# A change to a kernel

A Trainium2 kernel in raw Bass. Each change is traced through the code before it is run; then its result is given, and at the end why.

## The inputs

From the reference program:

~~~python
D_MODEL = 1024
BATCH = 1
SEQ = 512
DEPTH = 1
DEC_BATCH = 8
DEC_SEQ = 4
PAST_LEN = 2048
PAGE_SIZE = 128
HEAD_DIM = 64
ATTN_WIDTH = D_MODEL // 2
ATTN_HEADS = ATTN_WIDTH // HEAD_DIM
SSM_WIDTH = D_MODEL - ATTN_WIDTH
SSM_GROUP_CH = 16
SSM_GROUPS = SSM_WIDTH // SSM_GROUP_CH
SSM_STATE = 64
WINDOWS = (128, 512, 2048)
DILATIONS = (1, 4, 16)
MAX_WINDOW = 2048
N_BUCKETS = 32
MAX_EXACT = 16
BUCKET_MAX_DIST = 2048
N_EXPERT_GROUPS = 4
EXPERTS_PER_GROUP = 4
EXPERT_TOP_K = 2
D_EXPERT = 512
NORM_EPS = 1e-6
DT_MIN = 1e-3
DT_MAX = 1e-1
F32 = jnp.float32
kernel_name = "hymba_dilated_s5_hmoe_step"
~~~

The reference program's inputs, by name, type and shape:

~~~text
x_prompt: float32 [1, 512, 1024]
x_sample: float32 [8, 4, 1024]
c_prompt: float32 [1, 1024]
c_sample: float32 [8, 1024]
cache_k: float32 [1, 8, 2048, 8, 64]
cache_v: float32 [1, 8, 2048, 8, 64]
state_ssm_re: float32 [1, 8, 32, 64]
state_ssm_im: float32 [1, 8, 32, 64]
rel_bias: float32 [32, 8]
ada_w: float32 [1, 1024, 6144]
ada_b: float32 [1, 6144]
norm1_g: float32 [1, 1024]
w_in: float32 [1, 1024, 2048]
ssm_a_re: float32 [1, 32, 64]
ssm_a_im: float32 [1, 32, 64]
ssm_log_dt: float32 [1, 32]
ssm_b_re: float32 [1, 32, 64, 16]
ssm_b_im: float32 [1, 32, 64, 16]
ssm_c_re: float32 [1, 32, 16, 64]
ssm_c_im: float32 [1, 32, 16, 64]
ssm_d: float32 [1, 32, 16]
glu_a: float32 [1, 32, 16, 16]
glu_b: float32 [1, 32, 16, 16]
attn_out_g: float32 [1, 512]
ssm_out_g: float32 [1, 512]
w_out: float32 [1, 1024, 1024]
norm2_g: float32 [1, 1024]
router_g_w: float32 [1, 1024, 4]
router_g_b: float32 [1, 4]
router_e_w: float32 [1, 4, 1024, 4]
router_e_b: float32 [1, 4, 4]
w_gate: float32 [1, 4, 4, 1024, 512]
w_up: float32 [1, 4, 4, 1024, 512]
w_down: float32 [1, 4, 4, 512, 1024]
final_norm_g: float32 [1024]
~~~

## The kernel

This version passes the check below. Parts that the changes do not touch are left out, as marked.

~~~python
from contextlib import ExitStack
import numpy as np
import concourse.bass as bass
from concourse import mybir
F32 = mybir.dt.float32
U32 = mybir.dt.uint32
I32 = mybir.dt.int32
ALU = mybir.AluOpType
ACT = mybir.ActivationFunctionType
AX = mybir.AxisListType
P = 128
D = 1024
KD = D // P
SEQ = 512
NSEQ, TDEC = 8, 4
NS = NSEQ * TDEC
NTOK = SEQ + NS
TW = [P] * (SEQ // P) + [NS]
NT = len(TW)
QT = SEQ // P
# ... lines 21 to 25 left out
BUCKETS, MAX_EXACT = 32, 16
GRP, GC, ST = 32, 16, 64
STT = GRP * ST // P
CH = 128
NG, EPG = 4, 4
NE = NG * EPG
FE = 512
EPS = 1e-6
EXTRA = 8
NTILE = NE + EXTRA
NEG = -1.0e30
CROWS = [r for r in range(PAST) if r >= PAST - WINDOWS[1] or r % DILATIONS[2] < TDEC]
CK = len(CROWS)
CB = CK // P
DK = CK + NS
SLOT = 4096
# ... lines 42 to 92 left out
    cols, at = {}, 0
# ... lines 94 to 97 left out
    return np.concatenate(list(blocks.values()), axis=1), cols
# ... lines 99 to 112 left out
class Order:
    def __init__(self, eng, sem, base=0):
        self.eng, self.sem, self.n = eng, sem, base
    def __call__(self, ins):
        ins.then_inc(self.sem, 1)
        self.n += 1
        self.eng.wait_ge(self.sem, self.n)
# ... lines 120 to 123 left out
def _build(nc, I, O, ctx):
    B0 = 16512
    def at(name, shape, off, dt=F32):
        assert off % 32 == 0 and B0 + off + 4 * int(np.prod(shape[1:])) <= 229368, name
        return nc.alloc_sbuf_tensor_at(name, shape, dt, offset=B0 + off)
    def sem(name):
        return ctx.enter_context(nc.semaphore(name))
    RING, E, C, SM = 0, 65536, 98304, 98304 + 6656
    HT, QK, V, U = 106496, 123904, 141312, 151552
    TAB, W = 160256, 176640
# ... lines 134 to 138 left out
    ering = [at(f"ering{i}", [P, SLOT], RING + 16384 * i) for i in range(R2)]
# ... lines 140 to 142 left out
    def cst(name, rows=P):
        a, b = CCOL[name]
        return const[0:rows, a:b]
    sm_at = [SM]
    def small(name, cols, rows=P, dt=F32):
# ... lines 148 to 157 left out
    stat = small("stat", 64)
# ... lines 159 to 198 left out
    x2 = at("x2", [P, NT, D], QK)
    mod3P = at("mod3P", [P, 3, D], QK + 20480)
    mod3S = at("mod3S", [NS, 3, D], TAB)
    xt3 = at("xt3", [P, 2, D], W)
    h2 = at("h2", [P, 2, D], W + 8192)
    pt1, pt2 = at("pt1", [P, 2, D], W + 16384), at("pt2", [P, D], W + 24576)
    rw = at("rw", [P, KD, 20], W + 28672)
    rb = at("rb", [1, 20], W + 29312)
    rt_at = [TAB + 12288]
    def rt(name, shape, dt=F32):
        n = int(np.prod(shape[1:])) * 4
        if rt_at[0] <= W < rt_at[0] + n:
            rt_at[0] = W + 29440
        t = at(name, shape, rt_at[0], dt)
        rt_at[0] += (n + 31) // 32 * 32
        return t
    lg = rt("logits", [P, NT, 20])
    g4a, g4b, g4c = [rt(n, [P, NT, 4]) for n in ("g4a", "g4b", "g4c")]
    ghot = rt("ghot", [P, NT, 4])
    gmax, gsum = rt("gmax", [P, NT]), rt("gsum", [P, NT])
    e16 = rt("e16", [P, NT, NE])
    esel, o1, o2 = [rt(n, [P, NT, 4]) for n in ("esel", "o1", "o2")]
    v1, v2, w1, w2 = [rt(n, [P, NT]) for n in ("v1", "v2", "w1", "w2")]
    E1, E2, M = [rt(n, [P, NT, NE]) for n in ("E1", "E2", "M")]
    pos = rt("pos", [P, NT, NE])
    cnt, nx, xb, nx2 = [rt(n, [P, NE]) for n in ("cnt", "nx", "xb", "nx2")]
    slot = rt("slotrow", [P, NT, NE])
    sl = [rt("slot0", [P, NT]), rt("slot1", [P, NT])]
    ms = [rt("inslot0", [P, NT]), rt("inslot1", [P, NT])]
    td = rt("tile_dist", [P, NT, NTILE])
    tt = [rt("tile_tok0", [P, NT, NTILE]), rt("tile_tok1", [P, NT, NTILE])]
    tm = rt("tile_tmp", [P, NT, NTILE])
    slot1h = at("slot1h", [P, 2, NT, P], HT + 8192)
    gidx = rt("gidx", [P, NTILE], U32)
    sidx = rt("sidx", [P, 2, NT], U32)
# ... lines 234 to 239 stand in the diff
    a_s = at("a_s", [P, 2, FE], W + 16384)
    a_t = at("a_t", [P, 2, FE], W + 20480)
# ... lines 242 to 248 stand in the diff
    g_d = nc.dram_tensor("g_d", [HEADS, 640], F32).ap()
    h2_d = nc.dram_tensor("h2_d", [NTOK, D], F32).ap()
    y_d = nc.dram_tensor("y_d", [NTILE * P, D], F32).ap()
    made = {}
    def s(name):
        if name not in made:
            made[name] = sem("s_" + name)
        return made[name]
    rfull = [sem(f"ring_full{i}") for i in range(R1)]
    efull = [sem(f"ering_full{i}") for i in range(R2)]
    s_x = [sem(f"x_full{i}") for i in range(2)]
    s_modst = [sem(f"mod_stored{i}") for i in range(2)]
    s_toep = [sem(f"toep_full{i}") for i in range(2)]
# ... lines 262 to 268 stand in the diff
        eng.wait_ge(rfull[i % R1], 16 * (i // R1 + 1))
    def used(eng, i):
        if i < IT_WIN:
            eng.wait_ge(s("ada"), i + 1)
        elif i < IT_OH:
            it = i - IT_WIN
            if it == 2:
                eng.wait_ge(s("v"), NT)
            else:
                eng.wait_ge(s("z"), 8 * (it + 1 - (it > 2)))
        elif i == IT_OH:
            eng.wait_ge(s("dbp"), 1)
        elif i < IT_WO:
# ... lines 282 to 288 stand in the diff
    @block.sync
    def _(sp):
        for dst, srcd in ((const[:, :], I["const"]), (par[:, :], I["par"]), (cT[:, :, :], I["cT"]),
                          (ctab33[:, :], I["tab33"]), (ohp[:, :], I["oh_prompt"]),
                          (ct[0][:, :, :], I["ct_re"]), (ct[1][:, :, :], I["ct_im"]),
                          (adab[:, :], I["ada_b"]),
                          (ngain[:, 0, :], I["norm1_g"].partition_broadcast(NC)),
                          (ngain[:, 1, :], I["norm2_g"].partition_broadcast(NC))):
            sp.dma_start(dst, srcd).then_inc(s("init"), 16)
        ada_v = I["ada_w"].rearrange("(k p) n -> p k n", p=P)
        win_v = I["w_in"].rearrange("(k p) n -> p k n", p=P)
        wo_v = I["w_out"].rearrange("(k p) n -> p k n", p=P)
        def item(i):
            if i >= R1:
                used(sp, i - R1)
            r = ring[i % R1]
            if i < IT_WIN:
                c = i - IT_ADA
                dst, src = r[:, :].rearrange("p (k n) -> p k n", k=KD), ada_v[:, :, 512 * c:512 * (c + 1)]
            elif i < IT_OH:
                c = i - IT_WIN
                dst, src = r[:, :].rearrange("p (k n) -> p k n", k=KD), win_v[:, :, 512 * c:512 * (c + 1)]
            elif i == IT_OH:
                dst, src = r[0:BUCKETS + 1, 0:TDEC * DK], I["oh_decode"]
            elif i < IT_WO:
                g, m = divmod(i - IT_KV, 8)
                n = 4 * g + m % 4
                dst, src = r[:, 0:4 * CK], I["cache_v" if m >= 4 else "cache_k"][n]
            else:
                c = i - IT_WO
                dst, src = r[:, :].rearrange("p (k n) -> p k n", k=KD), wo_v[:, :, 512 * c:512 * (c + 1)]
            sp.dma_start(dst, src).then_inc(rfull[i % R1], 16)
        def x_tile(j):
            if j >= 2:
                sp.wait_ge(s("h"), j - 1)
            sp.dma_start(xt[0:TW[j], j % 2, :], I["x"][tok(j), :]).then_inc(s_x[j % 2], 16)
        for i in range(8):
            item(i)
        sp.wait_ge(s("tables"), 1)
# ... lines 328 to 331 left out
        for b in range(2):
            sp.wait_ge(s_modst[b], 16 * N_ADA // 2)
        sp.wait_ge(s("btT"), 8)
        sp.dma_start(modP[:, :, :], mod_d[0:1, 0:2 * D].rearrange("a (v n) -> (a v) n", v=2)
                     .partition_broadcast(P)).then_inc(s("modld"), 16)
# ... lines 337 to 343 left out
        sp.wait_ge(s("gluo"), QT + 1)
        sp.wait_ge(s("dOp"), NSEQ)
        sp.wait_ge(s("attS"), 1)
        sp.wait_ge(s("kvst"), 48)
        sp.dma_start(mod3P[:, :, :], mod_d[0:1, 2 * D:5 * D].rearrange("a (v n) -> (a v) n", v=3)
                     .partition_broadcast(P)).then_inc(s("mod3"), 16)
        for t in range(TDEC):
            sp.dma_start(mod3S[t:NS:TDEC, :, :], mod_d[1:NC, 2 * D:5 * D].rearrange("a (v n) -> a v n", v=3))\
              .then_inc(s("mod3"), 16)
        sp.wait_ge(s("attT"), NT)
        sp.wait_ge(s("ssmst"), 48)
        sp.dma_start(rw[:, :, :], I["router_w"]).then_inc(s("mod3"), 16)
        sp.dma_start(rb[:, :], I["router_b"]).then_inc(s("mod3"), 16)
        for j in range(NT):
            if j >= 2:
                sp.wait_ge(s("x2"), j - 1)
            sp.dma_start(xt3[0:TW[j], j % 2, :], I["x"][tok(j), :]).then_inc(s_x3[j % 2], 16)
        done = (s("egate"), s("eup"), s("ey"))
        def expert(e, u):
            for w, (name, k) in enumerate((("w_gate", KD), ("w_up", KD), ("w_down", FE // P))):
                yield (w, ering[3 * u + w][:, :].rearrange("p (k n) -> p k n", k=k),
                       I[name][bass.ds(e, 1)].rearrange("a (k p) n -> p (a k) n", p=P))
        for u in range(2):
            for w, dst, src in expert(u, u):
                m = 3 * u + w
                if m < R1:
                    used(sp, N_ITEMS - R1 + (m - N_ITEMS) % R1)
                if m >= 4:
                    sp.wait_ge(s("yp"), 4 * QT + 1)
                sp.dma_start(dst, src).then_inc(efull[m], 16)
        with sp.Fori(1, NE // 2) as i:
            for u in range(2):
                for w, dst, src in expert(2 * i + u, u):
# ... lines 377 to 388 stand in the diff
            sp.wait_ge(s_fst[b], 16 * ((NT - b + 1) // 2))
    @block.gpsimd
    def _(pool):
        o = Order(pool, s("pool_order"))
# ... lines 393 to 395 left out
        for half in range(2):
            for r in range(4):
                for b, src in enumerate((bbr, bbi)):
                    if half == 0 and r == 0 and b == 0:
                        pool.wait_ge(s("bbar"), 1)
                    rows = slice(64 * half, 64 * half + 64)
                    c0 = 32 * r + GC * half
                    ins = pool.tensor_copy(bpad[b][rows, r::4, c0:c0 + GC], src[rows, r::4, :])
                    o(ins)
        pool.sem_inc(s("bpad"), 1)
        for n, c in enumerate((2, 3, 8, 9)):
# ... lines 407 to 411 left out
        for j in range(NT):
            w = TW[j]
            pool.wait_ge(s("hA"), j + 1)
            sh = modP[:, 0, :] if j < QT else modS[:, 0, :]
# ... lines 416 to 426 left out
        for h in range(HEADS):
            if h >= 2:
                pool.wait_ge(s("S"), QT * (h - 1))
            pool.dma_start(toep[:, h % 2, :], bass.AP(g_d.tensor, 640 * h, [[1, P], [1, SEQ]]))\
                .then_inc(s_toep[h % 2], 16)
        pool.wait_ge(s("pt"), HEADS * QT)
# ... lines 433 to 438 stand in the diff
            o(pool.tensor_copy(qbd[r, :, h // 2, TDEC * h:TDEC * (h + 1)],
                               qkT[r, h // 2, SEQ:NTOK].rearrange("p (n t) -> p n t", t=TDEC)))
        pool.sem_inc(s("qbd"), 1)
# ... lines 442 to 451 left out
        for i in range(16):
# ... lines 453 to 460 left out
            if k == QT - 1:
# ... lines 462 to 475 left out
        pool.dma_start(h0v(gr), I["h0_re"]).then_inc(s("h0"), 16)
        pool.dma_start(h0v(gi), I["h0_im"]).then_inc(s("h0"), 16)
# ... lines 478 to 502 left out
        for j in range(NT):
            w = TW[j]
            m3 = mod3P if j < QT else mod3S
            pool.wait_ge(s("wog"), j + 1)
            pool.wait_ge(s_x3[j % 2], 16 * (j // 2 + 1))
            o(pool.tensor_tensor(pt2[0:w, :], pt1[0:w, j % 2, :], m3[0:w, 0, :], ALU.mult))
            pool.tensor_tensor(x2[0:w, j, :], pt2[0:w, :], xt3[0:w, j % 2, :], ALU.add).then_inc(s("x2"), 1)
            pool.wait_ge(s("hA"), NT + j + 1)
            pool.tensor_tensor(h2[0:w, j % 2, :], h2[0:w, j % 2, :], m3[0:w, 1, :], ALU.add).then_inc(s("h"), 1)
            pool.wait_ge(s("h"), NT + j + 1)
            pool.dma_start(h2_d[tok(j), :], h2[0:w, j % 2, :]).then_inc(s_h2st[j % 2], 16)
# ... lines 514 to 536 stand in the diff
        def f(out, in_, func, **kw):
            return nc.scalar.activation(out, in_, func, **kw)
        act.wait_ge(s("init"), 160)
        f(cE[:, :, :], cT[:, :, :], ACT.Exp, scale=-1.0).then_inc(s("cexp"), 1)
# ... lines 541 to 545 left out
        f(pr[:, 6, :], pr[:, 4, :], ACT.Sin, scale=0.5).then_inc(s("sin"), 1)
        for c in range(N_ADA):
# ... lines 548 to 551 left out
            f(modsb[:, c % 2, :], ps[0:NC, c % 2, :], ACT.Copy, bias=1.0 if scale_row else 0.0)\
# ... lines 553 to 558 left out
            if c == 3:
                for n in range(8):
                    act.wait_ge(s("btT"), n + 1)
                    b, q = n // 4, n % 4
                    f(bt[b][:, 4 * q:4 * q + 4, :], ps[:, 2 + n % 2, :].rearrange("p (a b) -> p a b", a=4), ACT.Copy)\
# ... lines 564 to 566 left out
        for j in range(NT):
            w = TW[j]
            act.wait_ge(s_x[j % 2], 16 * (j // 2 + 1))
            f(ps[0:w, 6:8, :], xt[0:w, j % 2, :].rearrange("p (a b) -> p a b", a=2), ACT.Square,
              accum_out=stat[0:w, j:j + 1]).then_inc(s("sq"), 1)
            act.wait_ge(s("rin"), j + 1)
            f(stat[0:w, 16 + j:17 + j], stat[0:w, 8 + j:9 + j], ACT.Sqrt).then_inc(s("rt"), 1)
# ... lines 574 to 577 left out
        for z in range(12):
            kind, c = divmod(z, 4)
            act.wait_ge(s("z"), 2 * z + 1)
            dst = qkT[:, 4 * kind + c, 0:SEQ] if kind < 2 else uT[:, c, 0:SEQ]
            f(dst, ps[:, z % 2, :], ACT.Copy, scale=DH ** -0.5 if kind == 0 else 1.0).then_inc(s("za"), 1)
# ... lines 583 to 586 left out
        act.dma_start(O["v"][0:SEQ, :].rearrange("(j p) n -> p j n", p=P), vrow[:, 0:QT, :]).then_inc(s("kvst"), 16)
        act.dma_start(O["v"][SEQ:NTOK, :], vrow[0:NS, QT, :]).then_inc(s("kvst"), 16)
        for st in range(HEADS * QT):
# ... lines 590 to 595 left out
            f(Sb[:, st % 2, 0:m], ps[:, st % 2, 0:m], ACT.Exp, bias=stat[:, 26 + st % 2:27 + st % 2],
              accum_out=stat[:, 28 + st % 2:29 + st % 2]).then_inc(s("P"), 1)
# ... lines 598 to 600 left out
            f(PTs[:, st % 2, 0:m], ps[:, 2 + st % 2, 0:m], ACT.Copy).then_inc(s("ptr"), 1)
        def att_norm(j):
            w = TW[j]
            f(ps[0:w, 0, :], att[0:w, j, :], ACT.Square, accum_out=stat[0:w, j:j + 1]).then_inc(s("sq"), 1)
            act.wait_ge(s("rin"), NT + j + 1)
            f(stat[0:w, 16 + j:17 + j], stat[0:w, 8 + j:9 + j], ACT.Sqrt).then_inc(s("rt"), 1)
        act.wait_ge(s("att"), HEADS * QT)
        for j in range(QT):
            att_norm(j)
        def gelu(n, w):
# ... lines 611 to 613 left out
            f(th[:, :, 0:w], y2[:, :, 0:w], ACT.Tanh, scale=float(np.sqrt(2.0 / np.pi))).then_inc(s("gth"), 1)
            act.wait_ge(s("glut"), n + 1)
            f(th[:, :, 0:w], ps[:, 6, 0:4 * w].rearrange("p (a b) -> p a b", a=4), ACT.Tanh, scale=0.25)\
                .then_inc(s("gate"), 1)
        def dec_exp(g):
# ... lines 619 to 623 left out
            f(dPT[:, 4:7, :], ps[:, 3, 0:3 * P].rearrange("p (a b) -> p a b", a=3), ACT.Copy)
            f(dPT[0:NS, 7, :], ps[0:NS, 3, 3 * P:4 * P], ACT.Copy).then_inc(s("dPta"), 1)
# ... lines 626 to 631 left out
        gelu(4, NS)
        act.wait_ge(s("attS"), 1)
        att_norm(QT)
        act.wait_ge(s("ssin"), 1)
# ... lines 636 to 642 stand in the diff
            act.wait_ge(s("x2"), j + 1)
            if j >= 2:
                act.wait_ge(s("hTp"), 2 * (NT + j - 1))
                act.wait_ge(s_h2st[j % 2], 16 * (j // 2))
            f(h2[0:w, j % 2, :], x2[0:w, j, :], ACT.Square,
              accum_out=stat[0:w, j:j + 1]).then_inc(s("sq"), 1)
            act.wait_ge(s("rin"), 2 * NT + j + 1)
            f(stat[0:w, 16 + j:17 + j], stat[0:w, 8 + j:9 + j], ACT.Sqrt).then_inc(s("rt"), 1)
            act.wait_ge(s("hTp"), 2 * (NT + j) + 1)
            f(h2T[:, 0:4, tok(j)], ps[:, 6, 0:4 * w].rearrange("p (a b) -> p a b", a=4), ACT.Copy)\
                .then_inc(s("hTa"), 1)
        act.wait_ge(s("h"), 2 * NT)
        act.wait_ge(s("x2"), NT)
        act.dma_start(mod3P[:, 1, :], mod_d[0:1, 5 * D:6 * D].partition_broadcast(P)).then_inc(s("endld"), 16)
        for t in range(TDEC):
            act.dma_start(mod3S[t:NS:TDEC, 0, :], mod_d[1:NC, 5 * D:6 * D]).then_inc(s("endld"), 16)
        act.dma_start(fgain[:, :], I["final_g"].partition_broadcast(P)).then_inc(s("endld"), 16)
        act.wait_ge(s("gexpin"), 1)
# ... lines 661 to 674 stand in the diff
            f(ysb[:, u, 0:512], ps[:, 6, :], ACT.Copy).then_inc(s("eya"), 1)
# ... lines 676 to 694 stand in the diff
              accum_out=stat[0:w, j:j + 1]).then_inc(s("sq"), 1)
            act.wait_ge(s("rin"), 3 * NT + j + 1)
            f(stat[0:w, 16 + j:17 + j], stat[0:w, 8 + j:9 + j], ACT.Sqrt).then_inc(s("rt"), 1)
            act.wait_ge(s("fo"), j + 1)
            act.dma_start(O["y"][tok(j), :], fo[0:w, j % 2, :]).then_inc(s_fst[j % 2], 16)
    @block.vector
    def _(dve):
        o = Order(dve, s("dve_order"))
        v = nc.vector
        tt_, ts_, stt = v.tensor_tensor, v.tensor_scalar, v.scalar_tensor_tensor
        o(v.memset(stat[:, :], 1.0))
# ... lines 706 to 710 left out
        o(ts_(lam_re, pa("a_re"), -1e-4, None, ALU.min))
# ... lines 712 to 716 left out
        o(ts_(q_(7), q_(3), 1.0 / (2 * np.pi), big, ALU.mult, ALU.add))
        o(ts_(q_(7), q_(7), -big, None, ALU.add))
        o(stt(out=q_(4), in0=q_(7), scalar=-c1, in1=q_(3), op0=ALU.mult, op1=ALU.add))
        o(stt(out=q_(4), in0=q_(7), scalar=-(2 * np.pi - c1), in1=q_(4), op0=ALU.mult, op1=ALU.add))
        ts_(q_(4), q_(4), 3.1415925, -3.1415925, ALU.min, ALU.max).then_inc(s("phr"), 1)
        dve.wait_ge(s("cexp"), 1)
        o(ts_(cE[:, :, :], cE[:, :, :], 1.0, None, ALU.add))
# ... lines 724 to 781 left out
        def rstd(j, w, width, n):
            dve.wait_ge(s("sq"), n)
            ts_(stat[0:w, 8 + j:9 + j], stat[0:w, j:j + 1], 1.0 / width, EPS, ALU.mult, ALU.add).then_inc(s("rin"), 1)
            dve.wait_ge(s("rt"), n)
            o(v.reciprocal(stat[0:w, 56 + j:57 + j], stat[0:w, 16 + j:17 + j]))
# ... lines 787 to 800 left out
        def z_small(z):
            kind, c = divmod(z, 4)
            dve.wait_ge(s("z"), 2 * z + 2)
            dst = qkT[:, 4 * kind + c, SEQ:NTOK] if kind < 2 else uT[:, c, SEQ:NTOK]
            ts_(dst, ps[:, 6 + z % 2, 0:NS], DH ** -0.5 if kind == 0 else 1.0, None, ALU.mult).then_inc(s("zd"), 1)
# ... lines 806 to 819 left out
        def row_max(st):
# ... lines 821 to 824 left out
            ts_(stat[:, 26 + b:27 + b], stat[:, 24 + b:25 + b], -1.0, None, ALU.mult).then_inc(s("sm"), 1)
        def head_out(st):
# ... lines 827 to 829 left out
            v.reciprocal(stat[:, 30 + b:31 + b], stat[:, 28 + b:29 + b]).then_inc(s("rd"), 1)
# ... lines 831 to 839 left out
        def att_tile(j):
            w = TW[j]
            rstd(j, w, AW, NT + j + 1)
            ts_(att[0:w, j, :], att[0:w, j, :], stat[0:w, 56 + j:57 + j], None, ALU.mult).then_inc(s("attn"), 1)
# ... lines 844 to 871 left out
        def gelu_glu(n, w, t0):
            dve.wait_ge(s("yp"), 4 * n + 4 if n < QT else 4 * QT + 1)
# ... lines 874 to 883 left out
            dve.wait_ge(s("gate"), n + 1)
# ... lines 885 to 892 left out
        def dec_softmax(g):
# ... lines 894 to 902 left out
            ts_(dstat[:, 4:5], dstat[:, 2:3], -1.0, None, ALU.mult).then_inc(s("dSm"), 1)
# ... lines 904 to 910 left out
        def dec_out(g):
            dve.wait_ge(s("dOp"), 4 * (g + 1))
            stt(out=dO[:, g, :], in0=ps[:, 4, :], scalar=dstat[:, 6:7], in1=cst("headsel"),
# ... lines 914 to 931 left out
        v.tensor_copy(att[0:NS, QT, :], ps[0:NS, 4, :]).then_inc(s("attS"), 1)
        gelu_glu(QT, NS, SEQ)
        att_tile(QT)
        dve.wait_ge(s("gluo"), NT)
        ts_(dstat[:, 16:16 + NT], dstat[:, 8:8 + NT], 1.0 / (D - AW), EPS, ALU.mult, ALU.add).then_inc(s("ssin"), 1)
        dve.wait_ge(s("ssrt"), 1)
        o(v.reciprocal(rssm[:, 0:NT], dstat[:, 24:24 + NT]))
        o(v.memset(lg[:, :, :], 0.0))
        dve.wait_ge(s("mod3"), 112)
# ... lines 941 to 946 stand in the diff
        for j in range(NT):
            w = TW[j]
            m3 = mod3P if j < QT else mod3S
            join(j)
            rstd(j, w, D, 2 * NT + j + 1)
            stt(out=h2[0:w, j % 2, :], in0=x2[0:w, j, :], scalar=stat[0:w, 56 + j:57 + j], in1=m3[0:w, 2, :],
# ... lines 953 to 961 left out
        first = cst("first").unsqueeze(1).broadcast_to([P, NT, 4])
        def first_max(hot, vals, top, t1):
            o(v.tensor_reduce(top[:, :], vals, AX.X, ALU.max))
            o(tt_(t1[:, :, :], vals, b4(top), ALU.is_equal))
            o(tt_(t1[:, :, :], t1[:, :, :], first, ALU.mult))
            o(v.tensor_reduce(gmax[:, :], t1[:, :, :], AX.X, ALU.max))
# ... lines 968 to 970 left out
        o(tt_(ghot[:, :, :], ghot[:, :, :], b4(cst("valid")), ALU.mult))
# ... lines 972 to 974 left out
        o(v.tensor_reduce(esel[:, :, :], e16[:, :, :].rearrange("p j (g e) -> p j e g", g=NG), AX.X, ALU.add))
        first_max(o1, esel[:, :, :], v1, g4c)
        o(stt(out=esel[:, :, :], in0=o1[:, :, :], scalar=NEG, in1=esel[:, :, :], op0=ALU.mult, op1=ALU.add))
# ... lines 978 to 983 left out
        o(v.tensor_reduce(gsum[:, :], g4b[:, :, :], AX.X, ALU.add))
        dve.wait_ge(s("gapexp"), 1)
        o(ts_(w1[:, :], w2[:, :], 1.0, None, ALU.add))
        o(tt_(w1[:, :], w1[:, :], gsum[:, :], ALU.mult))
        o(v.reciprocal(w1[:, :], w1[:, :]))
        o(tt_(w2[:, :], w2[:, :], w1[:, :], ALU.mult))
        dve.wait_ge(s("posp"), 1)
        o(v.tensor_copy(pos[:, :, :], ps[:, 0, 0:NT * NE].rearrange("p (j e) -> p j e", j=NT)))
        o(v.tensor_copy(cnt[:, :], ps[:, 1, 0:NE]))
        o(ts_(nx[:, :], cnt[:, :], float(P), None, ALU.is_gt))
        for i in range(2, -(-NTOK // P)):
            o(stt(out=nx[:, :], in0=cnt[:, :], scalar=float(P * i), in1=nx[:, :], op0=ALU.is_gt, op1=ALU.add))
        o(v.tensor_tensor_scan(xb[:, :], cst("ones")[:, 0:NE], nx[:, :], 0.0, ALU.mult, ALU.add))
        o(tt_(xb[:, :], xb[:, :], nx[:, :], ALU.subtract))
        be = lambda a: a[:, :].unsqueeze(1).broadcast_to([P, EXTRA, NE])
        jb = cst("jidx").unsqueeze(2).broadcast_to([P, EXTRA, NE])
        o(tt_(eid8[:, :, :], be(xb), jb, ALU.subtract))
        o(tt_(eid9[:, :, :], eid8[:, :, :], be(nx), ALU.add))
        o(ts_(eid9[:, :, :], eid9[:, :, :], 0.0, None, ALU.is_gt))
# ... lines 1003 to 1009 stand in the diff
        o(tt_(slot[:, :, :], slot[:, :, :], bj(nx2), ALU.mult))
        o(tt_(slot[:, :, :], slot[:, :, :], pos[:, :, :], ALU.add))
        o(tt_(slot[:, :, :], slot[:, :, :], bj(cst("ebase")), ALU.add))
        tbb = cst("tbase").unsqueeze(1).broadcast_to([P, NT, NTILE])
        bt_ = lambda a: a[:, :].unsqueeze(2).broadcast_to([P, NT, NTILE])
        for k, E_ in enumerate((E1, E2)):
            o(tt_(e16[:, :, :], E_[:, :, :], slot[:, :, :], ALU.mult))
            o(v.tensor_reduce(sl[k][:, :], e16[:, :, :], AX.X, ALU.add))
            o(v.tensor_copy(sidx[:, k, :], sl[k][:, :]))
            o(tt_(td[:, :, :], tbb, bt_(sl[k]), ALU.subtract))
            o(ts_(tm[:, :, :], td[:, :, :], -float(P), None, ALU.is_gt))
            o(stt(out=tt[k][:, :, :], in0=td[:, :, :], scalar=0.0, in1=tm[:, :, :], op0=ALU.is_le, op1=ALU.mult))
            o(tt_(tm[:, :, :], tt[k][:, :, :], td[:, :, :], ALU.mult))
            o(v.tensor_reduce(ms[k][:, :], tm[:, :, :], AX.X, ALU.add))
            o(ts_(ms[k][:, :], ms[k][:, :], -1.0, None, ALU.mult))
            o(tt_(slot1h[:, k, :, :], cst("iota").unsqueeze(1).broadcast_to([P, NT, P]),
                  ms[k][:, :].unsqueeze(2).broadcast_to([P, NT, P]), ALU.is_equal))
            o(tt_(tt[k][:, :, :], tt[k][:, :, :], bt_(cst("tokid")), ALU.mult))
            ins = tt_(tt[k][:, :, :], tt[k][:, :, :], bt_(cst("valid")), ALU.mult)
# ... lines 1029 to 1037 stand in the diff
            dve.wait_ge(s("esilu"), t + 1)
# ... lines 1039 to 1068 stand in the diff
        mm = t_.matmul
        ident = cst("ident")
        def tr(out, in_):
            n = in_.shape[0]
            return mm(out, lhsT=in_, rhs=ident[0:n, 0:n], start=True, stop=True, is_transpose=True)
        pe.wait_ge(s("init"), 160)
        mm(ps[0:HEADS, 6, :], ctab33[:, :], ohp[:, 0:512], start=True, stop=True)
        mm(ps[0:HEADS, 7, 0:128], ctab33[:, :], ohp[:, 512:640], start=True, stop=True).then_inc(s("gp"), 1)
        pe.wait_ge(s("cs"), 1)
        for c in range(N_ADA):
# ... lines 1079 to 1081 left out
            mm(out, cst("ones", 1)[:, 0:NC], adab[:, 512 * c:512 * (c + 1)], start=True, stop=False)
            wait_item(pe, IT_ADA + c)
            r = ring[(IT_ADA + c) % R1]
            for k in range(KD):
                ins = mm(out, cS[:, k, :], r[:, 512 * k:512 * (k + 1)], start=False, stop=k == KD - 1)
# ... lines 1087 to 1114 left out
        for it in range(N_WIN):
# ... lines 1116 to 1152 left out
        def scores(st):
            h, qt = divmod(st, QT)
            rows = slice(64 * (h % 2), 64 * (h % 2) + 64)
# ... lines 1156 to 1194 left out
        pe.wait_ge(s("attTe"), QT)
# ... lines 1196 to 1198 left out
        def dec_item(m):
# ... lines 1200 to 1202 left out
            rows = slice(32 * n4, 32 * n4 + 32)
# ... lines 1204 to 1274 left out
        pe.wait_ge(s("gluo"), QT)
# ... lines 1276 to 1285 left out
        pe.wait_ge(s("yread"), QT)
        hs = [a[:, :, :].rearrange("p a b -> p (a b)") for a in (hr, hi)]
        for t in range(STT):
            r_, q = t % 4, t // 4
            for n in range(2):
                ins = mm(ps[32 * r_:32 * r_ + 32, 7, NS * q:NS * (q + 1)], ct[n][:, t, :], hs[n][:, NS * t:NS * (t + 1)],
                         start=n == 0, stop=n == 1, tile_position=(0, 32 * r_))
        ins.then_inc(s("yp"), 1)
        s5_glu(QT, NS)
        att_t(QT)
# ... lines 1296 to 1299 left out
        def h2_t(j):
            w = TW[j]
# ... lines 1302 to 1305 left out
            for half in range(2):
                for c in range(4):
                    k = 4 * half + c
                    ins = tr(ps[:, 6 + half, w * c:w * (c + 1)], h2[0:w, j % 2, P * k:P * (k + 1)])
                ins.then_inc(s("hTp"), 1)
        def logits(j):
            w = TW[j]
# ... lines 1313 to 1315 left out
            mm(out, cst("ones", 1)[:, 0:w], rb[:, :], start=True, stop=False)
            for k in range(KD):
                ins = mm(out, h2T[:, k, tok(j)], rw[:, k, :], start=False, stop=k == KD - 1)
            ins.then_inc(s("lg"), 1)
# ... lines 1320 to 1335 stand in the diff
        h2_t(NT - 1)
        logits(NT - 1)
        pe.wait_ge(s("rM"), 1)
        for j in range(NT):
            for j2 in range(j + 1):
                mm(ps[:, 0, NE * j:NE * (j + 1)], cst("tri") if j2 == j else cst("ones"), M[:, j2, :],
                   start=j2 == 0, stop=j2 == j)
        for j in range(NT):
            ins = mm(ps[:, 1, 0:NE], cst("ones"), M[:, j, :], start=j == 0, stop=j == NT - 1)
        ins.then_inc(s("posp"), 1)
        pe.wait_ge(s("oneh"), 2)
        for k in range(2):
            for j in range(NT):
                ins = mm(ps[:, 2, 0:NTILE], slot1h[:, k, j, :], tt[k][:, j, :], start=k + j == 0,
                         stop=(k, j) == (1, NT - 1))
        ins.then_inc(s("idxp"), 1)
        def rows_t(t, u, wait_gather):
            pe.wait_ge(s_xg[u], wait_gather)
# ... lines 1354 to 1383 stand in the diff
                             start=c == 0, stop=c == 3)
# ... lines 1385 to 1399 stand in the diff
    x = {k: np.asarray(v) for k, v in inputs.items()}
    nc = bacc.Bacc("TRN2", target_bir_lowering=False, num_devices=1)
    def state(a):
        return np.ascontiguousarray(a.reshape((STT, P) + a.shape[2:]).swapaxes(0, 1))
    def channel(a):
        return np.ascontiguousarray(a.reshape(4, P).T)
    def blocks(a, n):
        g, r, c = a.shape
        out = np.zeros((g // n, n, r, n, c), a.dtype)
# ... lines 1409 to 1413 left out
           state(np.broadcast_to(x["ssm_log_dt"][0][:, None], (GRP, ST))),
           channel(x["ssm_d"][0].reshape(-1)), channel(x["attn_out_g"][0]), channel(x["ssm_out_g"][0]),
           state(x["ssm_b_re"][0]).reshape(P, -1), state(x["ssm_b_im"][0]).reshape(P, -1)]
# ... lines 1417 to 1422 stand in the diff
        "tab33": np.concatenate([x["rel_bias"], np.ones((1, HEADS), np.float32)]),
        "oh_prompt": OH_PROMPT, "oh_decode": OH_DECODE,
        "ct_re": blocks(x["ssm_c_re"][0].transpose(0, 2, 1), 2).transpose(1, 0, 2),
# ... lines 1426 to 1431 left out
        "x": np.concatenate([x["x_prompt"][0], x["x_sample"].reshape(NS, D)]),
# ... lines 1433 to 1435 left out
        "router_w": np.concatenate([x["router_g_w"][0], x["router_e_w"][0].transpose(1, 0, 2).reshape(D, NE)], axis=1)
        .reshape(KD, P, NG + NE).transpose(1, 0, 2),
        "router_b": np.concatenate([x["router_g_b"][0], x["router_e_b"][0].reshape(-1)])[None, :],
        "w_gate": x["w_gate"][0].reshape(NE, D, FE), "w_up": x["w_up"][0].reshape(NE, D, FE),
        "w_down": x["w_down"][0].reshape(NE, FE, D),
    }
    A = {k: np.ascontiguousarray(a) for k, a in A.items()}
    I = {k: nc.dram_tensor("in_" + k, a.shape, mybir.dt.from_np(a.dtype), kind="ExternalInput").ap()
         for k, a in A.items()}
    shapes = {"y": (NTOK, D), "kT": (AW, NTOK), "v": (NTOK, AW), "ssm_p": (P, 2, STT), "ssm_s": (P, 2 * STT * NSEQ)}
    O = {k: nc.dram_tensor("out_" + k, shp, F32, kind="ExternalOutput").ap() for k, shp in shapes.items()}
    build(nc, I, O)
    r = run_bass_kernel_spmd(nc, [{"in_" + k: a for k, a in A.items()}], core_ids=[0]).results[0]
    y, kT, v, sp, ss = (np.asarray(r["out_" + k]) for k in ("y", "kT", "v", "ssm_p", "ssm_s"))
    k = kT.T
    heads = lambda a, lead: np.ascontiguousarray(a.reshape(lead + (HEADS, DH)))
    sp = sp.transpose(1, 2, 0).reshape(2, 1, 1, GRP, ST)
# ... lines 1453 to 1458 left out
~~~

## The check

Each version is built for the chip and then run in the instruction-level simulator with its race detector on. The run must end, and the outputs must be finite and agree with the reference within bounds. A version can fail by a data race, a semaphore race, a deadlock, NaN or inf, wrong values, a read of memory that it has not written, or a refusal by the build. The simulator fills memory that was never written with NaN and refuses most reads of bytes that still belong to an earlier tile.

## Change 1, to the kernel above

~~~diff
--- before.py
+++ after.py
@@ -234,6 +234,7 @@
     eid8, eid9 = rt("eid8", [P, EXTRA, NE]), rt("eid9", [P, EXTRA, NE])
     eid = rt("eid", [P, EXTRA])
     eidi = rt("eidi", [P, EXTRA], I32)
+    xtot, npair = rt("extra_tiles", [P, 1]), rt("extra_pairs", [P, 1], I32)
     wk = [w1, w2]
     xg = at("xg", [P, 2, D], W)
     xgT = at("xgT", [P, 2, KD, P], W + 8192)
@@ -242,7 +243,7 @@
     aT = at("aT", [P, 2, 4, P], W + 24576)
     ysb = at("ysb", [P, 2, D], HT)
     fgain = at("fgain", [P, D], QK + 20480)
-    yg = at("yg", [P, 2, 2, D], W)
+    yg = at("yg", [P, NT, 2, D], RING)
     fo = at("fo", [P, 2, D], W + 16384)
     ps = nc.alloc_psum_tensor("ps", [P, 8, 512], F32)
     mod_d = nc.dram_tensor("mod_d", [NC, 6 * D], F32).ap()
@@ -262,7 +263,7 @@
     s_x3 = [sem(f"x3_full{i}") for i in range(2)]
     s_xg = [sem(f"xg_full{i}") for i in range(2)]
     s_yst = [sem(f"y_stored{i}") for i in range(2)]
-    s_yg = [sem(f"yg_full{i}") for i in range(2)]
+    s_yg = [sem(f"yg_full{j}") for j in range(NT)]
     s_fst = [sem(f"out_stored{i}") for i in range(2)]
     s_h2st = [sem(f"h2_stored{i}") for i in range(2)]
     def wait_item(eng, i):
@@ -282,7 +283,7 @@
             g, c = divmod(i - IT_KV, 8)
             eng.wait_ge(s("dS") if c < 4 else s("dOp"), 4 * g + c % 4 + 1)
         else:
-            eng.wait_ge(s("wo"), NT)
+            eng.wait_ge(s("woS"), NT)
     def tok(j):
         return slice(j * P, j * P + TW[j])
     block = ctx.enter_context(nc.Block())
@@ -377,12 +378,14 @@
                     sp.wait_ge(done[w], 2 * i + (u - 1))
                     sp.dma_start(dst, src).then_inc(efull[3 * u + w], 16)
         sp.wait_ge(s("eid"), 1)
+        pairs = sp.value_load(npair[0:1, 0:1], min_val=0, max_val=EXTRA // 2)
         with sp.Fori(0, EXTRA // 2) as i:
-            for u in range(2):
-                e = sp.value_load(eidi[0:1, bass.ds(2 * i + u, 1)], min_val=0, max_val=NE - 1)
-                for w, dst, src in expert(e, u):
-                    sp.wait_ge(done[w], 2 * i + (NE + u - 1))
-                    sp.dma_start(dst, src).then_inc(efull[3 * u + w], 16)
+            with sp.If(pairs > i):
+                for u in range(2):
+                    e = sp.value_load(eidi[0:1, bass.ds(2 * i + u, 1)], min_val=0, max_val=NE - 1)
+                    for w, dst, src in expert(e, u):
+                        sp.wait_ge(done[w], 2 * i + (NE + u - 1))
+                        sp.dma_start(dst, src).then_inc(efull[3 * u + w], 16)
         sp.wait_ge(s("kvst"), 48)
         sp.wait_ge(s("ssmst"), 48)
         for b in range(2):
@@ -433,6 +436,7 @@
         pool.wait_ge(s("pv"), HEADS * QT)
         pool.dma_start(glu[:, 0, :, :], I["glu_a"]).then_inc(s("glul"), 16)
         pool.dma_start(glu[:, 1, :, :], I["glu_b"]).then_inc(s("glul"), 16)
+        pool.dma_start(y_d[NE * P:NTILE * P, :], I["zero"].partition_broadcast(EXTRA * P)).then_inc(s("yzero"), 16)
         o(pool.memset(qbd[:, :, :, :], 0.0))
         for h in range(HEADS):
             r = slice(64 * (h % 2), 64 * (h % 2) + 64)
@@ -514,23 +518,35 @@
         pool.wait_ge(s_h2st[0], 48)
         pool.wait_ge(s_h2st[1], 32)
         pool.wait_ge(s("gidx"), 1)
-        for t in range(NTILE):
+        def gather(t):
             u = t % 2
             if t >= 2:
                 pool.wait_ge(s("xgp"), t - 1)
                 pool.wait_ge(s_xg[u], 16 * (t // 2))
             pool.indirect_dma_start(xg[:, u, :], None, h2_d, bass.IndirectOffsetOnAxis(ap=gidx[:, t:t + 1], axis=0))\
                 .then_inc(s_xg[u], 16)
+        for t in range(NE):
+            gather(t)
+        pool.wait_ge(s("eid"), 1)
+        pairs = pool.value_load(npair[0:1, 0:1], min_val=0, max_val=EXTRA // 2)
+        for i in range(EXTRA // 2):
+            with pool.If(pairs > i):
+                gather(NE + 2 * i)
+                gather(NE + 2 * i + 1)
         pool.wait_ge(s("y_all"), 1)
-        pool.wait_ge(s("xgp"), NTILE)
         for j in range(NT):
             w = TW[j]
             for k in range(2):
-                if j >= 2:
-                    pool.wait_ge(s("x3"), j - 1)
-                pool.indirect_dma_start(yg[0:w, j % 2, k, :], None, y_d,
+                pool.indirect_dma_start(yg[0:w, j, k, :], None, y_d,
                                         bass.IndirectOffsetOnAxis(ap=sidx[0:w, k, j:j + 1], axis=0))\
-                    .then_inc(s_yg[j % 2], 16)
+                    .then_inc(s_yg[j], 16)
+        for j in range(NT):
+            w = TW[j]
+            g2 = mod3P[0:w, 1, :] if j < QT else mod3S[0:w, 0, :]
+            pool.wait_ge(s("endld"), 96)
+            pool.wait_ge(s("ysum"), j + 1)
+            a = yg[0:w, j, 0, :]
+            pool.tensor_tensor(a, a, g2, ALU.mult).then_inc(s("ygate"), 1)
     @block.scalar
     def _(act):
         o = Order(act, s("act_order"))
@@ -636,7 +652,7 @@
         f(dstat[:, 24:24 + NT], dstat[:, 16:16 + NT], ACT.Sqrt).then_inc(s("ssrt"), 1)
         for j in range(NT):
             w = TW[j]
-            act.wait_ge(s("wo"), j + 1)
+            act.wait_ge(s("woA"), j + 1)
             if j >= 2:
                 act.wait_ge(s("x2"), j - 1)
             f(pt1[0:w, j % 2, :].rearrange("p (a b) -> p a b", a=2), ps[0:w, 0:2, :], ACT.Copy).then_inc(s("woa"), 1)
@@ -661,14 +677,16 @@
         f(g4b[:, :, :], g4a[:, :, :], ACT.Exp).then_inc(s("gexp"), 1)
         act.wait_ge(s("gapin"), 1)
         f(w2[:, :], v2[:, :], ACT.Exp).then_inc(s("gapexp"), 1)
-        def tile(t, u):
+        def rows(t, u):
             act.wait_ge(s("xgp"), t + 1)
             f(xgT[:, u, 0:4, :], ps[:, 4, :].rearrange("p (a b) -> p a b", a=4), ACT.Copy).then_inc(s("xga"), 1)
+        def gate(t, u):
             act.wait_ge(s("egate"), t + 1)
             f(a_t[:, u, :], ps[:, u, :], ACT.Tanh, scale=0.5).then_inc(s("eth"), 1)
+        def hidden(t, u):
             act.wait_ge(s("aTp"), t + 1)
             f(aT[:, u, :, :], ps[:, u, :].rearrange("p (a b) -> p a b", a=4), ACT.Copy).then_inc(s("aTe"), 1)
-        def finish_tile(t, u, dst, waity):
+        def finish(t, u, dst, waity):
             act.wait_ge(s("ey"), t + 1)
             if waity is not None:
                 act.wait_ge(s_yst[u], waity)
@@ -676,19 +694,52 @@
             act.wait_ge(s("eya"), t + 1)
             act.wait_ge(s("eyd"), t + 1)
             act.dma_start(dst, ysb[:, u, :]).then_inc(s_yst[u], 16)
+        def y_tile(t):
+            return y_d.rearrange("(t p) n -> t p n", p=P)[bass.ds(t, 1)].rearrange("t p n -> (t p) n")
+        rows(0, 0)
+        gate(0, 0)
+        rows(1, 1)
+        for t in (1, 2):
+            u = t % 2
+            gate(t, u)
+            hidden(t - 1, 1 - u)
+            rows(t + 1, 1 - u)
+            finish(t - 1, 1 - u, y_d[P * (t - 1):P * t, :], None)
+        with act.Fori(1, NE // 2 - 1) as i:
+            for u in (1, 0):
+                t = 2 * i + (2 - u)
+                gate(t, u)
+                hidden(2 * i + (1 - u), 1 - u)
+                rows(2 * i + (3 - u), 1 - u)
+                finish(2 * i + (1 - u), 1 - u, y_tile(2 * i + (1 - u)), 16 * i)
+        gate(NE - 1, 1)
+        hidden(NE - 2, 0)
+        finish(NE - 2, 0, y_tile(NE - 2), 16 * (NE // 2 - 1))
+        hidden(NE - 1, 1)
+        finish(NE - 1, 1, y_tile(NE - 1), 16 * (NE // 2 - 1))
+        act.wait_ge(s("eid"), 1)
+        act.wait_ge(s("yzero"), 16)
+        pairs = act.value_load(npair[0:1, 0:1], min_val=0, max_val=EXTRA // 2)
+        with act.Fori(0, EXTRA // 2) as i:
+            with act.If(pairs > i):
+                rows(2 * i + NE, 0)
+                gate(2 * i + NE, 0)
+                rows(2 * i + (NE + 1), 1)
+                gate(2 * i + (NE + 1), 1)
+                for u in range(2):
+                    hidden(2 * i + (NE + u), u)
+                    finish(2 * i + (NE + u), u, y_tile(2 * i + (NE + u)), 16 * i + 16 * (NE // 2))
         for u in range(2):
-            tile(u, u)
-            finish_tile(u, u, y_d[P * u:P * (u + 1), :], None)
-        with act.Fori(1, NTILE // 2) as i:
-            for u in range(2):
-                tile(2 * i + u, u)
-                finish_tile(2 * i + u, u,
-                            y_d.rearrange("(t p) n -> t p n", p=P)[bass.ds(2 * i + u, 1)]
-                            .rearrange("t p n -> (t p) n"), 16 * i)
-        for u in range(2):
-            act.wait_ge(s_yst[u], 16 * NTILE // 2)
+            act.wait_ge(s_yst[u], 16 * pairs + 16 * (NE // 2))
         act.sem_inc(s("y_all"), 1)
-        for j in range(NT):
+        for n in range(NT + 2):
+            if n < NT:
+                j, w = n, TW[n]
+                act.wait_ge(s_yg[j], 32)
+                f(yg[0:w, j, 0, :], yg[0:w, j, 0, :], ACT.Copy, scale=w1[0:w, j:j + 1]).then_inc(s("yw"), 1)
+            if n < 2:
+                continue
+            j = n - 2
             w = TW[j]
             act.wait_ge(s("x3"), j + 1)
             f(ps[0:w, 0:2, :], x2[0:w, j, :].rearrange("p (a b) -> p a b", a=2), ACT.Square,
@@ -941,6 +992,7 @@
         def join(j):
             w = TW[j]
             dve.wait_ge(s("woa"), j + 1)
+            dve.wait_ge(s("woS"), j + 1)
             a = pt1[0:w, j % 2, :].rearrange("p (a b) -> p a b", a=2)
             stt(out=a, in0=ps[0:w, 2:4, :], scalar=rssm[0:w, j:j + 1], in1=a, op0=ALU.mult, op1=ALU.add)\
                 .then_inc(s("wog"), 1)
@@ -1003,7 +1055,11 @@
         o(stt(out=eid9[:, :, :], in0=eid8[:, :, :], scalar=0.0, in1=eid9[:, :, :], op0=ALU.is_le, op1=ALU.mult))
         o(tt_(eid9[:, :, :], eid9[:, :, :], be(cst("eidx")), ALU.mult))
         o(v.tensor_reduce(eid[:, :], eid9[:, :, :], AX.X, ALU.add))
-        v.tensor_copy(eidi[:, :], eid[:, :]).then_inc(s("eid"), 1)
+        o(v.tensor_copy(eidi[:, :], eid[:, :]))
+        o(v.tensor_reduce(xtot[:, :], nx[:, :], AX.X, ALU.add))
+        o(ts_(eid[:, 0:EXTRA // 2], cst("jidx")[:, 0:EXTRA:2], xtot[:, 0:1], None, ALU.is_lt))
+        o(v.tensor_reduce(xtot[:, :], eid[:, 0:EXTRA // 2], AX.X, ALU.add))
+        v.tensor_copy(npair[:, :], xtot[:, :]).then_inc(s("eid"), 1)
         o(stt(out=nx2[:, :], in0=xb[:, :], scalar=float(P), in1=cst("exbase"), op0=ALU.mult, op1=ALU.add))
         bj = lambda a: a[:, :].unsqueeze(1).broadcast_to([P, NT, NE])
         o(ts_(slot[:, :, :], pos[:, :, :], float(P), None, ALU.is_ge))
@@ -1029,9 +1085,10 @@
             ins.then_inc(s("oneh"), 1)
         dve.wait_ge(s("idxp"), 1)
         v.tensor_copy(gidx[:, :], ps[:, 2, 0:NTILE]).then_inc(s("gidx"), 1)
-        def tile(t, u, wait_store):
+        def rows(t, u):
             dve.wait_ge(s("xgp"), t + 1)
             v.tensor_copy(xgT[:, u, 4:8, :], ps[:, 5, :].rearrange("p (a b) -> p a b", a=4)).then_inc(s("xgd"), 1)
+        def hidden(t, u):
             dve.wait_ge(s("eth"), t + 1)
             stt(out=a_s[:, u, :], in0=a_t[:, u, :], scalar=1.0, in1=ps[:, u, :], op0=ALU.add, op1=ALU.mult)\
                 .then_inc(s("esilu"), 1)
@@ -1039,30 +1096,55 @@
             dve.wait_ge(s("eup"), t + 1)
             stt(out=a_t[:, u, :], in0=a_s[:, u, :], scalar=0.5, in1=ps[:, 2 + u, :], op0=ALU.mult, op1=ALU.mult)\
                 .then_inc(s("ahid"), 1)
+        def finish(t, u, wait_store):
             dve.wait_ge(s("ey"), t + 1)
             if wait_store is not None:
                 dve.wait_ge(s_yst[u], wait_store)
             v.tensor_copy(ysb[:, u, 512:1024], ps[:, 7, :]).then_inc(s("eyd"), 1)
-        for u in range(2):
-            tile(u, u, None)
-        with dve.Fori(1, NTILE // 2) as i:
-            for u in range(2):
-                tile(2 * i + u, u, 16 * i)
-        dve.wait_ge(s("endld"), 96)
-        for j in range(NT):
-            w = TW[j]
-            g2 = mod3P[0:w, 1, :] if j < QT else mod3S[0:w, 0, :]
-            dve.wait_ge(s_yg[j % 2], 32 * (j // 2 + 1))
-            a, b = yg[0:w, j % 2, 0, :], yg[0:w, j % 2, 1, :]
-            o(ts_(a, a, w1[0:w, j:j + 1], None, ALU.mult))
-            o(stt(out=a, in0=b, scalar=w2[0:w, j:j + 1], in1=a, op0=ALU.mult, op1=ALU.add))
-            o(tt_(a, a, g2, ALU.mult))
-            tt_(x2[0:w, j, :], x2[0:w, j, :], a, ALU.add).then_inc(s("x3"), 1)
-            rstd(j, w, D, 3 * NT + j + 1)
-            if j >= 2:
-                dve.wait_ge(s_fst[j % 2], 16 * (j // 2))
-            stt(out=fo[0:w, j % 2, :], in0=x2[0:w, j, :], scalar=stat[0:w, 56 + j:57 + j], in1=fgain[0:w, :],
-                op0=ALU.mult, op1=ALU.mult).then_inc(s("fo"), 1)
+        rows(0, 0)
+        hidden(0, 0)
+        rows(1, 1)
+        for t in (1, 2):
+            u = t % 2
+            hidden(t, u)
+            rows(t + 1, 1 - u)
+            finish(t - 1, 1 - u, None)
+        with dve.Fori(1, NE // 2 - 1) as i:
+            for u in (1, 0):
+                hidden(2 * i + (2 - u), u)
+                rows(2 * i + (3 - u), 1 - u)
+                finish(2 * i + (1 - u), 1 - u, 16 * i)
+        hidden(NE - 1, 1)
+        finish(NE - 2, 0, 16 * (NE // 2 - 1))
+        finish(NE - 1, 1, 16 * (NE // 2 - 1))
+        dve.wait_ge(s("eid"), 1)
+        pairs = dve.value_load(npair[0:1, 0:1], min_val=0, max_val=EXTRA // 2)
+        with dve.Fori(0, EXTRA // 2) as i:
+            with dve.If(pairs > i):
+                for u in range(2):
+                    rows(2 * i + (NE + u), u)
+                    if u:
+                        hidden(2 * i + NE, 0)
+                hidden(2 * i + (NE + 1), 1)
+                for u in range(2):
+                    finish(2 * i + (NE + u), u, 16 * i + 16 * (NE // 2))
+        for n in range(NT + 2):
+            if n < NT:
+                j, w = n, TW[n]
+                dve.wait_ge(s("yw"), j + 1)
+                a, b = yg[0:w, j, 0, :], yg[0:w, j, 1, :]
+                stt(out=a, in0=b, scalar=w2[0:w, j:j + 1], in1=a, op0=ALU.mult, op1=ALU.add).then_inc(s("ysum"), 1)
+            if 1 <= n <= NT:
+                j, w = n - 1, TW[n - 1]
+                dve.wait_ge(s("ygate"), j + 1)
+                tt_(x2[0:w, j, :], x2[0:w, j, :], yg[0:w, j, 0, :], ALU.add).then_inc(s("x3"), 1)
+            if n >= 2:
+                j, w = n - 2, TW[n - 2]
+                rstd(j, w, D, 3 * NT + j + 1)
+                if j >= 2:
+                    dve.wait_ge(s_fst[j % 2], 16 * (j // 2))
+                stt(out=fo[0:w, j % 2, :], in0=x2[0:w, j, :], scalar=stat[0:w, 56 + j:57 + j], in1=fgain[0:w, :],
+                    op0=ALU.mult, op1=ALU.mult).then_inc(s("fo"), 1)
     @block.tensor
     def _(pe):
         t_ = nc.tensor
@@ -1320,16 +1402,15 @@
         pe.wait_ge(s("mod3"), 112)
         for j in range(NT):
             w = TW[j]
-            if j:
-                pe.wait_ge(s("woa"), j)
-                pe.wait_ge(s("wog"), j)
-            for half in range(2):
+            for half, (left, made_) in enumerate(((s("woa"), s("woA")), (s("wog"), s("woS")))):
+                if j:
+                    pe.wait_ge(left, j)
                 for n in range(2):
                     r = ring[(IT_WO + n) % R1]
                     for k in range(4 * half, 4 * half + 4):
                         ins = mm(ps[0:w, 2 * half + n, :], mixT[:, k, tok(j)], r[:, 512 * k:512 * (k + 1)],
                                  start=k % 4 == 0, stop=k % 4 == 3)
-            ins.then_inc(s("wo"), 1)
+                ins.then_inc(made_, 1)
             if j:
                 h2_t(j - 1)
                 logits(j - 1)
@@ -1354,30 +1435,31 @@
             for c in range(KD):
                 ins = tr(ps[:, 4 + c // 4, P * (c % 4):P * (c % 4 + 1)], xg[:, u, P * c:P * (c + 1)])
             ins.then_inc(s("xgp"), 1)
-        def tile(t, u, turn, nxt, old=True):
-            pe.wait_ge(s("xga"), t + 1)
-            pe.wait_ge(s("xgd"), t + 1)
-            if old:
-                pe.wait_ge(s("aTe"), t - 1)
-            for w, bank in ((0, u), (1, 2 + u)):
-                pe.wait_ge(efull[3 * u + w], 16 * turn)
-                r = ering[3 * u + w]
-                for k in range(KD):
-                    ins = mm(ps[:, bank, :], xgT[:, u, k, :], r[:, 512 * k:512 * (k + 1)],
-                             start=k == 0, stop=k == KD - 1)
-                ins.then_inc(s("egate") if w == 0 else s("eup"), 1)
-            if nxt is not None:
-                rows_t(t + 1, 1 - u, nxt)
+        def weights(w, u, turn):
+            pe.wait_ge(efull[3 * u + w], 16 * turn)
+            return ering[3 * u + w]
+        def half_in(t, u, w, turn, old=True):
+            if w == 0:
+                pe.wait_ge(s("xga"), t + 1)
+                pe.wait_ge(s("xgd"), t + 1)
+                if old:
+                    pe.wait_ge(s("aTe"), t - 1)
+            r = weights(w, u, turn)
+            for k in range(KD):
+                ins = mm(ps[:, 2 * w + u, :], xgT[:, u, k, :], r[:, 512 * k:512 * (k + 1)],
+                         start=k == 0, stop=k == KD - 1)
+            ins.then_inc(s("egate") if w == 0 else s("eup"), 1)
+        def hidden_t(t, u):
             pe.wait_ge(s("ahid"), t + 1)
             for c in range(4):
                 ins = tr(ps[:, u, P * c:P * (c + 1)], a_t[:, u, P * c:P * (c + 1)])
             ins.then_inc(s("aTp"), 1)
+        def down(t, u, turn, old=True):
             pe.wait_ge(s("aTe"), t + 1)
             if old:
                 pe.wait_ge(s("eya"), t)
                 pe.wait_ge(s("eyd"), t)
-            pe.wait_ge(efull[3 * u + 2], 16 * turn)
-            r = ering[3 * u + 2]
+            r = weights(2, u, turn)
             for n in range(2):
                 for c in range(4):
                     ins = mm(ps[:, 6 + n, :], aT[:, u, c, :], r[:, D * c + 512 * n:D * c + 512 * (n + 1)],
@@ -1385,15 +1467,45 @@
             ins.then_inc(s("ey"), 1)
         pe.wait_ge(s("gidx"), 1)
         rows_t(0, 0, 16)
-        tile(0, 0, 1, 16, old=False)
-        pe.wait_ge(s("eya"), 1)
-        pe.wait_ge(s("eyd"), 1)
-        tile(1, 1, 1, 32, old=False)
-        with pe.Fori(1, NTILE // 2 - 1) as i:
-            tile(2 * i, 0, i + 1, 16 * i + 16)
-            tile(2 * i + 1, 1, i + 1, 16 * i + 32)
-        tile(NTILE - 2, 0, NTILE // 2, 16 * (NTILE // 2))
-        tile(NTILE - 1, 1, NTILE // 2, None)
+        half_in(0, 0, 0, 1, old=False)
+        half_in(0, 0, 1, 1)
+        rows_t(1, 1, 16)
+        for t in (1, 2):
+            u = t % 2
+            half_in(t, u, 0, 1 + t // 2, old=t >= 2)
+            hidden_t(t - 1, 1 - u)
+            half_in(t, u, 1, 1 + t // 2)
+            rows_t(t + 1, 1 - u, 32)
+            down(t - 1, 1 - u, 1, old=t >= 2)
+        with pe.Fori(1, NE // 2 - 1) as i:
+            for u in (1, 0):
+                t = 2 * i + (2 - u)
+                half_in(t, u, 0, i + (2 - u))
+                hidden_t(2 * i + (1 - u), 1 - u)
+                half_in(t, u, 1, i + (2 - u))
+                rows_t(2 * i + (3 - u), 1 - u, 16 * i + 32)
+                down(2 * i + (1 - u), 1 - u, i + 1)
+        half_in(NE - 1, 1, 0, NE // 2)
+        hidden_t(NE - 2, 0)
+        half_in(NE - 1, 1, 1, NE // 2)
+        down(NE - 2, 0, NE // 2)
+        hidden_t(NE - 1, 1)
+        down(NE - 1, 1, NE // 2)
+        pe.wait_ge(s("eid"), 1)
+        pairs = pe.value_load(npair[0:1, 0:1], min_val=0, max_val=EXTRA // 2)
+        with pe.Fori(0, EXTRA // 2) as i:
+            with pe.If(pairs > i):
+                t, turn = 2 * i + NE, i + (NE // 2 + 1)
+                rows_t(t, 0, 16 * i + 16 * (NE // 2 + 1))
+                half_in(t, 0, 0, turn)
+                half_in(t, 0, 1, turn)
+                rows_t(t + 1, 1, 16 * i + 16 * (NE // 2 + 1))
+                half_in(t + 1, 1, 0, turn)
+                hidden_t(t, 0)
+                half_in(t + 1, 1, 1, turn)
+                down(t, 0, turn)
+                hidden_t(t + 1, 1)
+                down(t + 1, 1, turn)
 def kernel(**inputs):
     import concourse.bacc as bacc
     from concourse.bass_utils import run_bass_kernel_spmd
@@ -1417,6 +1529,7 @@
     ck = x["cache_k"][0][:, CROWS]
     cv = x["cache_v"][0][:, CROWS]
     A = {
+        "zero": np.zeros(D, np.float32),
         "const": CONST,
         "par": np.concatenate(par, axis=1),
         "cT": c_all.reshape(NC, KD, P).transpose(2, 1, 0),
~~~

### Trace

1. Hunks in order.
- Adds `xtot`, `npair` after `eidi`.
- Moves `yg` from W to RING as [P, 5, 2, 1024]; `s_yg` becomes five semaphores.
- `used` waits on `woS` for the last ring items.
- SP, Pool, Activation, Vector and PE put the extra tiles under `If(pairs > i)`.
- Pool zero-fills y_d rows 2048..3071, gathers all of `yg` at once, and multiplies by the gate.
- Activation and Vector split a tile into rows, gate, hidden and finish, skewed by one tile; the final loop is skewed by two.
- `wo` splits into `woA` (banks 0, 1) and `woS` (banks 2, 3).
- Vector computes `npair`; PE gets `half_in`, `hidden_t`, `down`; the input `zero` is new.

2. Space for `rt`. Start 160256 + 12288 = 172544. lg 416, g4 and ghot 384, gmax and gsum 64, e16 320, esel/o1/o2 288, v/w 128, E1/E2/M 960, pos 320, cnt..nx2 256, slot 320, sl and ms 128, td 480 give 176608. tt0 would cross W = 176640, so it starts at W + 29440 = 206080. tt0, tt1, tm 1440, gidx 96, sidx 64, eid8/9 1024, eid and eidi 64 give 208768. The two new tiles end at 208832, against 229368 - 16512 = 212856. `aT` ends at W + 28672 and `rb` at W + 29392, both below this. It fits.

3. `npair`. `nx` is the extra tile count per expert. The sum goes to `xtot`, `ts_(eid[:, 0:4], jidx[:, 0:8:2], xtot, is_lt)` counts even indices below the total, and the sum is ceil(total/2). `eid` is overwritten only after `o(v.tensor_copy(eidi...))` completed. There are 1088 assignments, so the extra tiles are at most 8 and pairs at most 4. The `eid` increment sits on the `npair` copy; `eidi` was complete earlier through `o`. Every `value_load` stands after `wait_ge(s("eid"), 1)`. The next `stt` writes `nx2`, not these bytes. Closed.

4. The `wo` split. For tile j, half 0 writes banks 0, 1 after `woa >= j`; half 1 writes banks 2, 3 after `wog >= j`. Activation reads 0, 1 after `woA >= j+1`. Does Vector read 2, 3 too early? `join` adds `dve.wait_ge(s("woS"), j + 1)`. `pt1` keeps its `x2 >= j-1` wait. SP reuses the ring after `woS >= 5`, which the last reading matmul signals. Other users of `s("wo")` in left-out lines cannot be checked.

5. PE first trips: rows_t(0), half_in(0) gate and up, rows_t(1); t=1: gate(1), hidden_t(0), up(1), rows_t(2), down(0); t=2: gate(2), hidden_t(1), up(2), rows_t(3), down(1). `rows_t` waits only for its gather; are banks 4, 5 free? Before each rows_t(t+1), `half_in(t, u, 0)` waited `xga` and `xgd >= t+1`, so both readers finished. For rows_t(16), half_in(15) did this; for rows_t(17), half_in(16). Closed.

6. Loop counts. i=1: u=1 gives t=3, turn i+1 = 2, rows_t(4) at 48 (third gather of slot 0), down(2) turn 2. u=0 gives t=4, turn 3, rows_t(5) at 48, down(3) turn 2. i=3: t=7 turn 4, rows_t(8) at 80, fifth gather. i=6: t=13 turn 7, t=14 turn 8, rows_t(15) at 128. Tail: half_in(15) turn 8, down(14) and down(15) turn 8. Extra i=0: gather 144, turn 9. All match.

7. Banks u and 2+u. half_in(t) gate overwrites bank u after `aTe >= t-1`, so tile t-2's transposes are evacuated. hidden_t(t) overwrites bank u after `ahid >= t+1`, which follows Vector's first read (`esilu`) and Activation's Tanh (`eth`). up(t) overwrites bank 2+u after hidden_t(t-2) saw `ahid >= t-1`. Neighbouring tiles use the other bank. Banks 6, 7: down(t) waits `eya`, `eyd >= t`; down(1) has old=True, and only down(0) skips it. Closed.

8. SBUF reuse. xgT[u] for t+2 is written after `xgp >= t+3`, signalled by PE after both halves of tile t; the Trainium skill's tensor engine page says matmuls complete in program order. a_t[u] is rewritten after `egate >= t+1`, which comes after hidden_t(t-2). aT[u] is rewritten after `aTp`, later than down(t-2). xg keeps `xgp >= t-1` in `gather`.

9. Is there a cycle? At step t, PE gate(t) needs Vector rows(t), which stands after Vector hidden(t-1), needing up(t-1) and Tanh(t-1): both were issued in the previous step. Activation's order is gate(t), hidden(t-1), rows(t+1), finish(t-1); finish needs `eyd >= t`, and Vector reaches it after hidden(t), which needs up(t), before down(t-1) on PE. SP loads tile 3's gate weights after `ey >= 1`, given by down(0) at t=1; PE needs them at t=3. Tail: Vector hidden(15), finish(14), finish(15); PE up(15), down(14), hidden_t(15), down(15). No cycle.

10. Extra pair i=0. PE: rows 16, gate, up, rows 17, gate 17, hidden 16, up 17, down 16, hidden 17, down 17. Vector: rows 16, rows 17, hidden 16, hidden 17, finish 16, 17. Activation: rows 16, gate 16, rows 17, gate 17, hidden 16, finish 16, hidden 17, finish 17. down(17) needs `aTe >= 18`, after finish(16), which needs only `ey >= 17` and `eyd >= 17`. SP waits `egate >= 15` for tile 16 and `ey >= 16` for tile 17. It runs; all engines branch on the same value, so skipped pairs leave no unmatched wait.

11. `ysb` waits. finish(2) wants s_yst[0] at 16 and finish(3) s_yst[1] at 16; i=6, finish(13) 96, with six stores before it; finish(14) and (15) 112; extra 128 + 16i. The final wait is 128 + 16 * pairs. Each slot has one store in flight, so the DMA page's shared-semaphore hazard is absent.

12. y_d. Could a gather meet unwritten rows? Tiles 0..15 cover rows 0..2047 and the fill covers the rest. Does the fill race with extra stores? `act.wait_ge(s("yzero"), 16)` precedes them, and `y_all` carries that order to Pool. Both DRAM sides are [1024, 1024]; left-out text hides how the builder treats a broadcast of 1024, though a DRAM source has no SBUF partitions.

13. `yg` at RING spans 40960 bytes: ering 0, 1 and half of 2. Writers wait for `y_all`, which follows all stores, thus all `ey`, thus all reads. SP has no load beyond the pairs, and every load was waited for by PE. The removed `xgp >= NTILE` wait guarded W, which `yg` no longer uses.

14. Final loop. s_yg[j] totals 32 from two gathers, and Activation waits for all 32. `scale=w1[...]` is a [P, 1] operand, which the Trainium skill's ScalarE page allows as a pointer operand. Then `yw`, Vector's sum, `ysum`, Pool's product on SBUF, `ygate`, Vector's add, `x3`. Who orders `fgain` now that Vector lost `endld`? Pool waits `endld >= 96` (six loads) before `ygate`, and Vector waits `ygate >= 1` at n=1, before the first `fo` at n=2. n=2: Activation gives yw 3, then wants x3 >= 1, given by Vector at n=1. n=6: both handle j=4, with sq, rin and rt at 20. `fo` reuse waits s_fst at 16 * (j//2). No cycle.

15. Weighing. No printed line yields a fault. The riskiest new access is the gather into `yg` over the expert weight slots, closed by `pool.wait_ge(s("y_all"), 1)` behind the dynamic store count. What remains is builder acceptance of `If` on register values, the wide broadcast, and unseen users of `wo`. The forecast is a pass.

Verdict before the run: it passes the check (chance of passing: 86 in 100).

### Result

The version passed the check.

## Why change 1 passed

A near version failed with a semaphore race:

~~~text
SemaphoreRace: Activation (I-2025) waits for semaphore $175 s_yg >= 32, which can be met by Pool (I-1321) (incremented it to 16), Pool (I-1324) (incremented it to 32) and also by Pool (I-1345) (incremented it to 144), Pool (I-1348) (incremented it to 160): on hardware the wait may pass after either.
~~~

From that version to this one:

~~~diff
--- before.py
+++ after.py
@@ -264,4 +264,5 @@
     s_xg = [sem(f"xg_full{i}") for i in range(2)]
     s_yst = [sem(f"y_stored{i}") for i in range(2)]
+    s_yg = [sem(f"yg_full{j}") for j in range(NT)]
     s_fst = [sem(f"out_stored{i}") for i in range(2)]
     s_h2st = [sem(f"h2_stored{i}") for i in range(2)]
@@ -539,5 +540,5 @@
                 pool.indirect_dma_start(yg[0:w, j, k, :], None, y_d,
                                         bass.IndirectOffsetOnAxis(ap=sidx[0:w, k, j:j + 1], axis=0))\
-                    .then_inc(s("yg"), 16)
+                    .then_inc(s_yg[j], 16)
         for j in range(NT):
             w = TW[j]
@@ -735,5 +736,5 @@
             if n < NT:
                 j, w = n, TW[n]
-                act.wait_ge(s("yg"), 32 * (j + 1))
+                act.wait_ge(s_yg[j], 32)
                 f(yg[0:w, j, 0, :], yg[0:w, j, 0, :], ACT.Copy, scale=w1[0:w, j:j + 1]).then_inc(s("yw"), 1)
             if n < 2:
~~~

All ten gathers into `yg` are now issued after `pool.wait_ge(s("y_all"), 1)` with no wait between them; the old `pool.wait_ge(s("x3"), j - 1)`, which kept a slot's next pair behind the consumption of its last, is gone. A partial count over several pairs would therefore be ambiguous. `s_yg = [sem(f"yg_full{j}") for j in range(NT)]` keeps it right: each semaphore receives exactly two increments of 16, and `act.wait_ge(s_yg[j], 32)` asks for the whole total, so no other gather can meet it.

The near version sent all ten to `s("yg")` and waited for `32 * (j + 1)`. Its message says that `s_yg >= 32` can be met by Pool I-1321 and I-1324 (16, 32) and also by I-1345 and I-1348 (144, 160). By those totals, the latter are the ninth and tenth gathers, tile 4's. Activation could then scale `yg[0:w, 0, 0, :]` before tile 0's rows have landed.

The rule comes from the message, and the Trainium skill's page "DMA: Bandwidth & Descriptors" agrees: DMAs in flight that share a semaphore can fill each other's counts, so it gives each in-flight slot its own. Stale reads on a chip from the near version: likely, not run.

The trace in hindsight. The forecast was right. Step 14 decided it: two gathers total 32 per `s_yg[j]` and Activation waits for all 32. It did not ask what one shared count would do; step 11 named that hazard only for the stores, and step 15 ranked the reuse of the expert weight slots as the main risk instead.

Step 10 is false where it says finish(16) "needs only `ey >= 17` and `eyd >= 17`": it also waits for `s_yst[0] >= 128` and `eya >= 17`. The eight earlier even-tile stores and its own copy meet these, so the no-hang conclusion stands.

The pass settles, for the build and simulator, the doubts on `If`, the 1024-row broadcast and unseen users of `wo`; step 15 had left all three open, and steps 4 and 12 had tied the last two to left-out lines.

To carry over. When a change removes the waits between DMAs so that several are in flight together, check that every increment which a wait does not count is ordered after that wait or after the increments it counts. A semaphore that only the wait's own DMAs increment, waited for at its full total, meets this.
